# A change to a kernel

A Trainium2 kernel in raw Bass. Each change is traced through the code before it is run; then its result is given, and at the end why.

## The inputs

From the reference program:

~~~python
D_MODEL = 2048
BATCH = 1
SEQ = 256
DEPTH = 1
HEAD_DIM = 64
N_HEADS_TOTAL = D_MODEL // HEAD_DIM
N_HEADS_A = N_HEADS_TOTAL // 4
N_KV_A = N_HEADS_A // 4
N_HEADS_B = N_HEADS_TOTAL // 4
N_HEADS_C = N_HEADS_TOTAL // 2
BLOCK = 128
WINDOW_A = 128
DILATED_PAIRS = ((128, 1), (512, 4), (2048, 16))
N_BUCKETS = 32
T5_MAX_DIST = 2048
D_FF = 256 * (-(-(8 * D_MODEL // 3) // 256))
CONV_WIDTH = 3
EPS = 1e-6
NEG_INF = -1e30
A_Q = N_HEADS_A * HEAD_DIM
A_KV = N_KV_A * HEAD_DIM
B_W = N_HEADS_B * HEAD_DIM
C_W = N_HEADS_C * HEAD_DIM
IN_WIDTH = A_Q + 2 * A_KV + 3 * B_W + 3 * C_W
MIX_WIDTH = A_Q + B_W + C_W
DEPTH_2 = 2
GRID_W = 64
CTX_LEN = 256
N_MIXERS = 2
N_POOL_LAYERS = (DEPTH_2 + N_MIXERS - 1) // N_MIXERS
N_MLA_LAYERS = DEPTH_2 // N_MIXERS
POOL_WIDTH = D_MODEL
POOL_GROUPS = 4
POOL_GROUP_DIM = POOL_WIDTH // POOL_GROUPS
POOL_WINDOWS = (2, 4, 8, 16)
MLA_HEADS = 16
Q_LORA_RANK = 512
KV_LORA_RANK = 512
QK_NOPE_DIM = 128
QK_ROPE_DIM = 64
V_HEAD_DIM = 128
def setup_inputs(seed=0):
    out = dict(first_inputs(seed))
    for name, value in second_inputs(seed + 1).items():
        if name != "x":
            out[name + "_2"] = value
    return out
def setup_inputs(seed=0):
    import zlib
    import numpy as np
    out = dict(_drawn_inputs(seed))
    spreads = {}
    factors = {'a_q_gain': 6.169,
     'a_k_gain': 7.846,
     'a_sinks': 40.955,
     'c_q_gain': 4.794,
     'c_k_gain': 5.183,
     'mix_out_gain': 3.412,
     'ffn_norm': 4.783,
     'conv_b': 4.823,
     'ada_b_2': 35.284,
     'pool_b_grp_2': 64.0,
     'mla_q_norm_2': 34.713,
     'ctx_2': 2.82,
     'pre_norm_2': 5.004,
     'post_norm_2': 8.0,
     'pool_scale_2': 8.0,
     'mla_kv_norm_2': 8.0}
    for name, (base, spread) in spreads.items():
        noise = np.random.default_rng([zlib.crc32(name.encode()), seed]).standard_normal(out[name].shape)
        drawn = base * np.exp(spread * noise) if base else spread * noise
        out[name] = __import__('jax').numpy.asarray(drawn.astype(out[name].dtype))
    for name, factor in factors.items():
        out[name] = (out[name] * factor).astype(out[name].dtype)
    return out
~~~

## The kernel

This version passes the check below. Parts that the changes do not touch are left out, as marked.

~~~python
import math
from contextlib import ExitStack
import numpy as np
import concourse.bass as bass
from concourse import mybir
F32 = mybir.dt.float32
F32R = mybir.dt.float32r
ALU = mybir.AluOpType
ACT = mybir.ActivationFunctionType
AX_X = mybir.AxisListType.X
P = 128
KIB = 1024
# ... lines 13 to 18 left out
HEADS_A, KV_A, HEADS_B, HEADS_C = 8, 2, 8, 16
IN_W = 5376
HEADS = HEADS_A + HEADS_B + HEADS_C
# ... lines 22 to 66 left out
NORM_BEFORE = [sum(q in HSS_OF for q in range(p)) for p in range(len(IN_PANELS) + 1)]
def in_chunks(p):
    return KT * IN_PANELS[p][3] // (CK_T * W)
IN_AT = [sum(in_chunks(q) for q in range(p)) for p in range(len(IN_PANELS) + 1)]
# ... lines 71 to 73 left out
OUT_AT = [IN_AT[-1] + sum(GROUPS[g][1] // CK_T for g, _ in OUT_PANELS[:q]) for q in range(len(OUT_PANELS) + 1)]
# ... lines 75 to 77 left out
S_BEHIND, U_BEHIND, V_BEHIND, M_BEHIND = 1, 3, 4, 5
N_BURSTS = HEADS + M_BEHIND
BURST = ([19 + 3 * k for k in range(8)] + [43 + 5 * k // 2 for k in range(8)] + [63 + 2 * k for k in range(8)]
         + [79 + 23 * k // 12 for k in range(N_BURSTS - 24)])
QK_READY = {0: IN_AT[2], 8: IN_AT[5], 16: IN_AT[8], 24: IN_AT[10]}
STAGE_AT = [max(BURST[max(k - PAIR, 0)] if k >= PAIR else 0, QK_READY[k // 8 * 8]) for k in range(HEADS)]
FIRST_ADA = [20 + 3 * m for m in range(2 * CH)]
FIRST_ADA_TURNS = [47, 72]
GROUP_MEAN_AT = [BURST[12] + 1, BURST[28] + 1, BURST[36] + 1]
# ... lines 87 to 136 left out
def bursts_at(c):
    return [b for b in range(N_BURSTS) if BURST[b] == c]
# ... lines 139 to 179 left out
    before = np.where(i[:, None] < i[None, :], 0.0, NEG)
# ... lines 181 to 204 left out
class Norm:
    def __init__(self, sig, src, xn, stats, hi, lo, nk, scale, shift=None, tmp=None, own_means=False, parts=None, by_panels=None):
# ... lines 207 to 218 left out
        if not own_means:
            sig.rows += sum(b - a for part, (a, b) in enumerate(self.parts) if part != by_panels)
# ... lines 221 to 224 left out
def two_block_kernel(nc, t, out, consts):
    ctx = ExitStack()
    with ctx:
# ... lines 228 to 409 left out
        qk_turned, qk_ready, scored, logits_ready, exp_done, p_turned, pt_ready, pv_done, out_taken = (
            sem(n) for n in ("qk_turned", "qk_ready", "scored", "logits_ready", "exp_done", "p_turned", "pt_ready", "pv_done", "out_taken"))
# ... lines 412 to 592 left out
        def norm_mean(dve, n, part=0):
# ... lines 594 to 599 left out
            else:
                dve.wait_ge(n.squared, n.rows0 + sum(b - a for a, b in n.parts[:part + 1]))
# ... lines 602 to 696 left out
        heads = [Head(k) for k in range(HEADS)]
        N_SOFT = HEADS - HEADS_B
        def headed(b, behind, kinds):
            k = b - behind
            return heads[k] if 0 <= k < HEADS and heads[k].kind in kinds else None
# ... lines 702 to 837 left out
        def _(pool):
# ... lines 839 to 871 left out
            for c in range(N_FIRST):
# ... lines 873 to 878 left out
                for k in range(HEADS):
# ... lines 880 to 893 left out
            yout_roots(1)
        @block.scalar
        def _(act):
            act.dma_start(ident2[:, :], consts["ident"]).then_inc(attn_loaded, 16)
            act.dma_start(attn_rows[:, :], t["attn_norm"][0].rearrange("(r p) -> r p", p=P)).then_inc(attn_loaded, 16)
            for dst, src in ((stick, "stick"), (onehot, "onehot")):
                act.dma_start(dst[:], consts[src]).then_inc(consts_loaded, 16)
            act.dma_start(table[0:N_BUCKETS, :], t["rel_bias_table"]).then_inc(table_loaded, 16)
            act.dma_start(sinks[:, :], bass.AP(t["a_sinks"].tensor, 0, [[0, P], [1, HEADS_A]])).then_inc(table_loaded, 16)
            act.wait_ge(vecs_cleared, 1)
            for (tile, row), n, src in VECS[ACT_VECS]:
                act.dma_start(vec_rows[row:row + n, tile, :], src.rearrange("(r p) -> r p", p=P)).then_inc(vecs_loaded, 16)
            act.sem_inc(yout_taken[0], PAIR)
            act.sem_inc(yout_taken[1], PAIR)
            act.sem_inc(mla_taken, PAIR)
            for s in (x_squared, u_staged[0], u_staged[1], g_hi_done):
                act.sem_inc(s, FREE)
            act.wait_ge(attn_ready, 1)
            x_high(act, 0, 0)
            his(act, 0, 0, 0, 0, 2)
            x_high(act, 0, 1)
            his(act, 0, 0, 0, 2, RING)
            x_high(act, 0, 2)
            x_high(act, 0, 3)
            def take_in(p):
                tile, to, _, width = IN_PANELS[p]
                banks = ps[:, PAIR * first_half(p):PAIR * first_half(p) + TT, :]
                act.wait_ge(chunks_used, used(first_at(IN_AT[p + 1])))
                for i in range(TT):
                    ins = act.activation(proj[tile][:, i, to:to + width], banks[:, i, 0:width], ACT.Identity,
                                         scale=x_stats(0)[2][:, i:i + 1])
                ins.then_inc(proj_taken, 1)
                if p in HSS_OF:
                    w = HSS_OF[p][1] * HD
                    act.wait_ge(proj_taken, p + 1)
                    for i in range(TT):
                        ins = act.activation(banks[:, i, 0:w], banks[:, i, 0:w], ACT.Square, scale=x_stats(0)[2][:, i:i + 1])
                    ins.then_inc(heads_squared, 1)
            def qk_columns(h):
                act.wait_ge(qk_turned, h.n + 1)
                if h.n >= PAIR:
                    act.wait_ge(scored, h.n - PAIR + 1)
                act.activation(qkt[:, h.slot, 0, :], ps[0:HD, 4, 0:SEQ], ACT.Identity,
                               scale=HD ** -0.5 if h.kind == "b" else gqk[:, int(h.kind == "c"):int(h.kind == "c") + 1])
                act.activation(qkt[:, h.slot, 1, :], ps[HD:2 * HD, 4, 0:SEQ], ACT.Identity).then_inc(qk_ready, 1)
            def mix_high(j):
                act.wait_ge(mix_turned, j + 1)
                act.activation(mix_hi[mix_tile(j)], ps[:, 4, SEQ:2 * SEQ], ACT.Identity, scale=col(V_MIX, mix_tile(j)))\
                   .then_inc(mix_hi_done, 1)
            def mix_square(j):
                act.wait_ge(out_taken, 2 * j + 2)
                for i in range(TT):
                    if j or i:
                        act.wait_ge(mix_squared, j * TT + i)
                    act.activation(mix_squares[:, i, :], mixed[:, j % PAIR, i, :], ACT.Square,
                                   accum_out=mix_sums[:, i, mix_tile(j):mix_tile(j) + 1]).then_inc(mix_squared, 1)
            def soft_exp(h):
                act.wait_ge(negmax_ready, h.s + 1)
                if h.s >= PAIR:
                    act.wait_ge(p_turned, h.s - PAIR + 1)
                if h.s >= SMALL:
                    act.wait_ge(recip_ready, h.s - SMALL + 1)
                for i, sl in enumerate((slice(0, P), slice(P, 3 * P))):
                    ins = act.activation(probs[:, h.slot, sl], logits[:, h.slot, sl], ACT.Exp, bias=nm[:, h.small, i:i + 1],
                                         accum_out=sums[:, h.small, i:i + 1])
                    if h.kind == "a":
                        ins = act.activation(esink[:, h.small, i:i + 1], sinks[:, h.member:h.member + 1], ACT.Exp,
                                             bias=nm[:, h.small, i:i + 1])
                ins.then_inc(exp_done, 1)
            def stick_logs(p):
                w = stick_pair(b_w, p)
                act.wait_ge(logits_ready, 2 * p + 2)
                if p >= PAIR:
                    act.wait_ge(pv_done, 2 * (p - PAIR) + 2)
                act.activation(w, stick_pair(b_z, p), ACT.Abs).then_inc(b_abs, 1)
                act.wait_ge(b_abs, p + 1)
                act.activation(w, w, ACT.Exp, scale=-1.0).then_inc(b_exp, 1)
                act.wait_ge(b_exp, p + 1)
                act.activation(w, w, ACT.Ln, bias=1.0).then_inc(b_ln, 1)
            def stick_weights(h):
# ... lines 974 to 986 stand in the diff
                if c < D // W:
                    act.wait_ge(x_loaded[c], 16)
                    panel_squares(act, 0, c, x_squares[:, :])
                if c == CH - 2:
                    act.wait_ge(ext_ready, 2)
                    for to, e, n in ((0, 0, HEADS_A), (HEADS_A, 1, HEADS_C)):
                        act.dma_start(bias_rows[to:to + n, :, :], ext[0:n, e, :].unsqueeze(1).to_broadcast([n, SHIFTS, 3 * P]))\
                           .then_inc(bias_stored, 16)
                if c == CH + 1:
                    act.wait_ge(cols_ready, 4)
                    act.activation(csil[:, :, :].rearrange("p a b -> p (a b)"), cols_of(V_C, 2 * KT), ACT.Silu).then_inc(c_silu, 1)
                for p in range(len(IN_PANELS)):
                    if IN_AT[p + 1] == c + 1:
                        if p == 0:
                            act.wait_ge(x_root, 1)
                        if IN_PANELS[p][0] == TILE_C1:
                            act.wait_ge(bias_stored, 2 * 16)
                        take_in(p)
                for b in bursts_at(c):
                    if headed(b, S_BEHIND, "ac"):
                        soft_exp(headed(b, S_BEHIND, "ac"))
                    if headed(b, S_BEHIND, "b") and b % 2 == 0:
                        stick_logs(b // 2 - 1)
                    if mix_pair(b) is not None:
                        mix_square(mix_pair(b))
                if c + 1 in X_TURN_AT or c + 1 == N_FIRST:
                    n = X_TURN_AT.index(c + 1) if c + 1 in X_TURN_AT else D // W - 1
                    act.wait_ge(attn_added, 8 + n + 1)
                    panel_squares(act, 1, n, x_squares[:, :])
            def stage_u(n, which, used_chunks):
                act.wait_ge(chunks_used, used_chunks)
                act.wait_ge(g_lo_done, FREE + n) if which == 0 else act.wait_ge(gated, FREE + n)
                for i in range(TT):
                    ins = act.activation(ustage[:, which, i, :], ps[:, 2 * which + i, :], ACT.Identity, scale=x_stats(1)[2][:, i:i + 1])
                ins.then_inc(u_staged[which], 1)
            def tap_two(i, which):
                act.wait_ge(u_turned[which], i + 1)
                for m in range(4):
                    ch = i * 4 + which * FT + m
                    ins = act.activation(conv[which][:, m, :], turned_u(m), ACT.Identity,
                                         scale=cols[:, bass.ds(ch + V_CONV[2][0] * P + V_CONV[2][1], 1)],
                                         bias=cols[:, bass.ds(ch + V_CONV_B[0] * P + V_CONV_B[1], 1)])
                ins.then_inc(tap2[which], 1)
            def up_and_gate(n, first, i, order, j0, last):
                step = len(order)
                ahead = lambda j: place(order, j0 + j) + RING
                done = lambda j: i * step + used(first + place(order, j0 + j))
                his(act, first, i, step, ahead(0), ahead(2))
                tap_two(n, 0)
                his(act, first, i, step, ahead(2), ahead(CH))
                act.wait_ge(taps[0], FREE + n * 2 + 2)
                act.activation(conv[0], conv[0], ACT.Silu).then_inc(gate_silu, 1)
                stage_u(n, 1, done(CH))
                if not last:
                    his(act, first, i, step, ahead(CH), ahead(CH + 2))
                tap_two(n, 1)
                if not last:
                    his(act, first, i, step, ahead(CH + 2), ahead(CH + 5))
                act.wait_ge(gated, FREE + n + 1)
                act.activation(g_hi[:, bass.ds(n * 4, 4), :], product[:, :, :], ACT.Copy).then_inc(g_hi_done, 1)
                if not last:
                    his(act, first, i, step, ahead(CH + 5), ahead(2 * CH))
                    stage_u(n + 1, 0, done(2 * CH))
            his(act, C_UP, 0, 0, RING, 1 + RING)
            x_high(act, 1, D // W - 1)
            his(act, C_UP, 0, 0, 1 + RING, CH + RING)
            act.wait_ge(x_root, 2)
            stage_u(0, 0, used(C_UP + CH))
            with act.Fori(0, UP_TURNS) as i:
                for e in range(UP_PAIRS):
                    up_and_gate(i * UP_PAIRS + e, C_UP_LOOP, i, UP_ORDER, e * 2 * CH, False)
            up_and_gate(N_UP - 1, C_UP_LAST, 0, PANEL_ORDER, 0, True)
            act.dma_start(xn4[:, TT:, :], t["ctx_2"][0].rearrange("(t p) d -> p t d", p=P)).then_inc(ctx_loaded, 16)
            step, mid = len(DOWN_ORDER), place(DOWN_ORDER, FT // CK_T) + RING
            for i in range(D // W // 2):
                his(act, C_DOWN, i, step, RING, mid)
                act.wait_ge(ffn_added, i * 2 + PAIR + 1)
                panel_squares(act, 2, i * 2, ps[:, 6, :])
                his(act, C_DOWN, i, step, mid, step)
                if i == D // W // 2 - 1:
# ... lines 1067 to 1196 left out
        def _(dve):
# ... lines 1198 to 1225 left out
            def head_sums(p):
                h0, n = HSS_OF[p]
                dve.wait_ge(heads_squared, NORM_BEFORE[p] + 1)
                v = ps[:, PAIR * first_half(p):PAIR * first_half(p) + TT, 0:n * HD].rearrange("p t (h e) -> p t h e", e=HD)
                dve.reduce_sum(hss[:, :, h0:h0 + n], v, AX_X).then_inc(heads_summed, 1)
            def soft_logits(h):
                row = bias[:, h.bias, :]
                dve.wait_ge(scored, h.n + 1)
                if h.s >= PAIR:
                    dve.wait_ge(exp_done, h.s - PAIR + 1)
                dve.scalar_tensor_tensor(logits[:, h.slot, 0:P], ps[:, 5, 0:P], HD ** 0.5, row[:, P:2 * P], ALU.mult, ALU.add)
                dve.scalar_tensor_tensor(logits[:, h.slot, P:3 * P], ps[:, 5, P:3 * P], HD ** 0.5, row, ALU.mult, ALU.add)\
                   .then_inc(logits_ready, 1)
                dve.wait_ge(logits_ready, h.n + 1)
                dve.reduce_max(mx[:, h.small, 0:1], logits[:, h.slot, 0:P], AX_X)
                dve.reduce_max(mx[:, h.small, 1:2], logits[:, h.slot, P:3 * P], AX_X).then_inc(max_ready, 1)
                dve.wait_ge(max_ready, h.s + 1)
                if h.kind == "a":
                    dve.tensor_scalar(nm[:, h.small, :], mx[:, h.small, :], sinks[:, h.member:h.member + 1], -1.0, ALU.max, ALU.mult)\
                       .then_inc(negmax_ready, 1)
                else:
                    dve.tensor_scalar(nm[:, h.small, :], mx[:, h.small, :], -1.0, None, ALU.mult).then_inc(negmax_ready, 1)
            def stick_logits(h):
                dve.wait_ge(scored, h.n + 1)
                if h.n >= 2 * PAIR:
                    dve.wait_ge(b_weights, h.n - 2 * PAIR + 1)
                dve.tensor_tensor(stick_one(b_z, h), ps[:, 5, 0:3 * P], stick[:, 0:3 * P], ALU.add).then_inc(logits_ready, 1)
            def stick_soft(p):
                w = stick_pair(b_w, p)
                dve.wait_ge(b_ln, p + 1)
                dve.scalar_tensor_tensor(w, stick_pair(b_z, p), 0.0, w, ALU.max, ALU.add).then_inc(b_soft, 1)
            def stick_exponent(h):
                dve.wait_ge(b_summed, h.n + 1)
                dve.tensor_tensor(stick_one(b_z, h), stick_one(b_z, h), ps[:, 6, 0:3 * P], ALU.add).then_inc(b_exponent, 1)
            def soft_turned(h):
                dve.wait_ge(p_turned, h.s + 1)
                if h.s >= PAIR:
                    dve.wait_ge(pv_done, h.n - PAIR + 1)
                dve.tensor_copy(probs_t[:, h.slot, :], ps[:, 6, 0:3 * P]).then_inc(pt_ready, 1)
            def soft_recip(h):
                dve.wait_ge(exp_done, h.s + 1)
                if h.kind == "a":
                    dve.tensor_tensor(sums[:, h.small, :], sums[:, h.small, :], esink[:, h.small, :], ALU.add).then_inc(den_ready, 1)
                    dve.wait_ge(den_ready, h.member + 1)
                dve.reciprocal(recip[:, h.small, :], sums[:, h.small, :]).then_inc(recip_ready, 1)
            def head_taken(h):
                j = h.n // 2
                dve.wait_ge(pv_done, h.n + 1)
                if j >= PAIR:
                    dve.wait_ge(mix_turned, j - PAIR + 1)
                    dve.wait_ge(mix_squared, TT * (j - PAIR + 1))
                to = mixed[:, j % PAIR, :, h.n % 2 * HD:(h.n % 2 + 1) * HD]
                v = ps[:, 7, 0:2 * HD].rearrange("p (a b) -> p a b", a=2)
                if h.kind == "b":
                    dve.tensor_copy(to, v).then_inc(out_taken, 1)
                else:
                    dve.wait_ge(recip_ready, h.s + 1)
                    dve.tensor_tensor(to, v, recip[:, h.small, :].unsqueeze(2).to_broadcast([P, TT, HD]), ALU.mult).then_inc(out_taken, 1)
            def mix_low(j):
                kt = mix_tile(j)
                dve.wait_ge(mix_hi_done, j + 1)
                dve.scalar_tensor_tensor(mix_lo[kt], ps[:, 4, SEQ:2 * SEQ], col(V_MIX, kt), mix_hi[kt].bitcast(F32),
                                         ALU.mult, ALU.subtract).then_inc(mix_lo_done, 1)
            def group_mean(g):
                kt0, n = GROUPS[g]
                total, mean, _ = group_stats(g)
                dve.wait_ge(mix_squared, TT * (4, 12, 16)[g])
                dve.reduce_sum(total, mix_sums[:, :, kt0:kt0 + n], AX_X).then_inc(mix_summed, 1)
                dve.wait_ge(mix_summed, g + 1)
                dve.tensor_scalar(mean, total, 1.0 / (n * P), EPS, ALU.mult, ALU.add).then_inc(mix_mean, 1)
            def add_out(q):
                g, n = OUT_PANELS[q]
                half = first_half(len(IN_PANELS) + q)
                dve.wait_ge(mix_root, g + 1)
                dve.wait_ge(chunks_used, used(first_at(OUT_AT[q + 1])))
                for i in range(TT):
                    v = xres[:, i, n * W:(n + 1) * W]
                    ins = dve.scalar_tensor_tensor(v, ps[:, PAIR * half + i, :], group_stats(g)[2][:, i:i + 1], v, ALU.mult, ALU.add)
                ins.then_inc(attn_added, 1)
            for c in range(N_FIRST):
# ... lines 1306 to 1311 stand in the diff
                            dve.wait_ge(bias_loaded, 16 * P // SHIFTS)
# ... lines 1313 to 1326 stand in the diff
                    take_ada(dve, FIRST_ADA_TURNS.index(c), 7)
                if c in X_TURN_AT:
                    x_low(dve, 1, X_TURN_AT.index(c))
                if c in GROUP_MEAN_AT:
                    group_mean(GROUP_MEAN_AT.index(c))
                if c == RING:
                    vector_columns()
                    x_mean_square(dve, 0)
                if c == CH - 2:
                    bias_rows_ready()
                if c == FIRST_ADA[0]:
                    dve.wait_ge(c_silu, 1)
                for q in range(len(OUT_PANELS)):
                    if OUT_AT[q + 1] == c + 1:
                        add_out(q)
                los(dve, 0, 0, 0, first_at(c) + RING, first_at(c + 1) + RING)
                for b in bursts_at(c - 1):
                    if headed(b, S_BEHIND, "b") and b % 2 == 0:
                        stick_soft(b // 2 - 1)
            def add_panel(done, c, half, col0):
                dve.wait_ge(chunks_used, c)
                v = xres[:, :, bass.ds(col0, W)]
                dve.tensor_tensor(v, ps[:, 2 * half:2 * half + 2, :], v, ALU.add).then_inc(done, 1)
            def older_taps(i, which):
                dve.wait_ge(tap2[which], i + 1)
                for back in (1, 2):
                    vec = V_CONV[2 - back]
                    for m in range(4):
                        ch = i * 4 + which * FT + m
                        ins = dve.scalar_tensor_tensor(conv[which][:, m, back:SEQ], turned_u(m)[:, 0:SEQ - back],
                                                       cols[:, bass.ds(ch + vec[0] * P + vec[1], 1)], conv[which][:, m, back:SEQ],
                                                       ALU.mult, ALU.add)
                    ins.then_inc(taps[which], 1)
                    dve.wait_ge(taps[which], FREE + i * 2 + back)
            def up_and_gate(n, first, i, order, j0, last):
                ahead = lambda j: place(order, j0 + j) + RING
                split = lambda a, b: los(dve, first, i, len(order), a, b, ADA_UP, 1, 1)
                split(ahead(0), ahead(2))
                older_taps(n, 0)
                split(ahead(2), ahead(CH) if last else ahead(CH + 2))
                older_taps(n, 1)
                dve.wait_ge(gate_silu, n + 1)
                dve.tensor_tensor(product[:, :, :], conv[0], conv[1], ALU.mult).then_inc(gated, 1)
                if not last:
                    split(ahead(CH + 2), ahead(CH + 4))
                dve.wait_ge(g_hi_done, FREE + n + 1)
                dve.tensor_tensor(g_lo[:, bass.ds(n * 4, 4), :], product[:, :, :], g_hi[:, bass.ds(n * 4, 4), :].bitcast(F32),
                                  ALU.subtract).then_inc(g_lo_done, 1)
                if not last:
                    split(ahead(CH + 4), ahead(2 * CH))
            los(dve, C_UP, 0, 0, RING, 1 + RING)
            x_low(dve, 1, D // W - 1)
            x_mean_square(dve, 1)
            los(dve, C_UP, 0, 0, 1 + RING, CH + RING)
            with dve.Fori(0, UP_TURNS) as i:
                for e in range(UP_PAIRS):
                    up_and_gate(i * UP_PAIRS + e, C_UP_LOOP, i, UP_ORDER, e * 2 * CH, False)
                take_ada(dve, i + ADA_UP, 5)
            up_and_gate(N_UP - 1, C_UP_LAST, 0, PANEL_ORDER, 0, True)
            n = FT // CK_T
            for i in range(D // W // 2):
                order = DOWN_ORDER
                mid = place(order, DOWN_TURN) + 1 + RING
                end = place(order, n) + RING
                los(dve, C_DOWN, i, len(order), RING, end, ADA_DOWN, 2)
                add_panel(ffn_added, i * len(order) + used(C_DOWN + end - RING), 0, i * 2 * W)
                los(dve, C_DOWN, i, len(order), end, mid, ADA_DOWN, 2)
                take_ada(dve, i * 2 + ADA_DOWN, 5)
                los(dve, C_DOWN, i, len(order), mid, len(order), ADA_DOWN, 2)
                if i == D // W // 2 - 1:
                    norm_mean(dve, n_pool, 0)
                    norm_apply(dve, n_pool, 0)
                los(dve, C_DOWN, i, len(order), len(order), len(order) + RING - 1)
                take_ada(dve, i * 2 + ADA_DOWN + 1, 5)
                add_panel(ffn_added, i * len(order) + used(C_DOWN + len(order)), 1, i * 2 * W + W)
                los(dve, C_DOWN, i, len(order), len(order) + RING - 1, len(order) + RING)
            def scales(layer, pre):
                v = adat[:, layer, 0:2 * KT, :]
                dve.wait_ge(ada_taken, FREE + layer * ADA_PANELS + SHIFT_AND_SCALE)
                dve.tensor_tensor(v, v, cols_of(V_ADA_B[layer], 2 * KT).unsqueeze(2).to_broadcast([P, 2 * KT, 2]), ALU.add)\
# ... lines 1407 to 1606 left out
            dve.wait_ge(kr_hi_done, 1)
            dve.tensor_tensor(kr_lo[:, :, :], ps[:, 4:6, :], kr_hi[:, :, :].bitcast(F32), ALU.subtract).then_inc(kr_lo_done, 1)
            dve.wait_ge(gate_silu5, TT)
            with dve.Fori(0, PAIRS - 1) as i:
                pair_max(i)
                pair_turned(i, (0, 1))
                pair_rope(i + 1)
                los(dve, C_HEADS, i, 4, 2 * RING, 2 * RING + 2)
                pair_gate(i, (0, 1))
                pair_turned(i, (2, 3))
                pair_kn_lo(i + 1)
                pair_gate(i, (2, 3))
                pair_q_lo(i + 1)
                pair_v(i + 1)
                los(dve, C_HEADS, i, 4, 2 * RING + 2, 2 * RING + 4)
                pair_out_lo(i)
            pair_max(PAIRS - 1)
            for ms in ((0, 1), (2, 3)):
                pair_turned(PAIRS - 1, ms)
                pair_gate(PAIRS - 1, ms)
            pair_out_lo(PAIRS - 1)
            dve.wait_ge(gates_loaded, 16 * 3)
            for n in range(D // W):
                los(dve, C_MLA_OUT + n * CH, 0, 0, RING, RING + CH)
                yout_gated(1, n, 2 * (n % 2))
            yout_mean_square(1)
            for i in range(TT):
                yout_join(1, i, xres[:, i, :], xres[:, i, :])
        @block.tensor
        def _(pe):
            pe.sem_inc(chunks_used, RING)
            pe.sem_inc(ada_turned, PAIR)
            def turn_vectors():
                pe.wait_ge(vecs_loaded, 16 * len(VECS[ACT_VECS]))
                pe.wait_ge(more_vecs_loaded, 16 * (len(VECS[POOL_VECS]) + len(GAINS)))
                for v in range(VEC_TILES):
                    mm = pe.transpose(ps[:, v // 4, (v % 4) * P:(v % 4 + 1) * P], vec_rows[:, v, :], ident)
                mm.then_inc(vecs_turned, 1)
            def bias_by_distance():
                pe.wait_ge(consts_loaded, 16 * 2)
                pe.wait_ge(table_loaded, 32)
                pe.wait_ge(consts_set, 3)
                pe.wait_ge(cols_ready, 3)
                pe.matmul(ps[0:HEADS_A, 0, 0:384], table[:, 0:HEADS_A], onehot[:, 0, :], start=True, stop=True)
                pe.matmul(ps[0:HEADS_C, 1, 0:384], table[:, HEADS_A:N_TAB], onehot[:, 1, :], start=True, stop=True).then_inc(ext_done, 1)
            def turn_qk(h):
                pe.wait_ge(staged, h.n * 2 + 2)
                if h.n:
                    pe.wait_ge(qk_ready, h.n)
                for i in range(TT):
                    mm = pe.transpose(ps[:, 4, i * P:(i + 1) * P], stage[:, h.slot, i, :, :].rearrange("p a b -> p (a b)"), ident)
                mm.then_inc(qk_turned, 1)
            def scores(h):
                pe.wait_ge(qk_ready, h.n + 1)
                if h.n:
                    pe.wait_ge(logits_ready, h.n)
                q, k = qkt[:, h.slot, 0, :], qkt[:, h.slot, 1, :]
                if h.kind == "b":
                    pe.matmul(ps[:, 5, 0:2 * P], k[:, 0:P], q, start=True, stop=True)
                    pe.matmul(ps[:, 5, 2 * P:3 * P], k[:, P:2 * P], q[:, P:2 * P], start=True, stop=True).then_inc(scored, 1)
                else:
                    pe.matmul(ps[:, 5, 0:P], q[:, 0:P], k[:, 0:P], start=True, stop=True)
                    pe.matmul(ps[:, 5, P:3 * P], q[:, P:2 * P], k, start=True, stop=True).then_inc(scored, 1)
            def soft_turn(h):
                pe.wait_ge(exp_done, h.s + 1)
                if h.s:
                    pe.wait_ge(pt_ready, h.s)
                else:
                    pe.wait_ge(b_exponent, HEADS_B)
                for b in range(3):
                    mm = pe.transpose(ps[:, 6, b * P:(b + 1) * P], probs[:, h.slot, b * P:(b + 1) * P], ident)
                mm.then_inc(p_turned, 1)
            def stick_sum(h):
                pe.wait_ge(b_soft, h.n // 2 + 1)
                if h.n:
                    pe.wait_ge(b_exponent, h.n)
                w = stick_one(b_w, h)
                pe.matmul(ps[:, 6, 0:3 * P], stick[:, 3 * P:4 * P], w, start=True, stop=False)
                pe.matmul(ps[:, 6, P:2 * P], negones, w[:, 2 * P:3 * P], start=False, stop=True).then_inc(b_summed, 1)
            def head_out(h):
# ... lines 1687 to 1693 stand in the diff
                    pe.wait_ge(b_weights, h.n + 1)
                    weights = stick_one(b_w, h)
                else:
                    pe.wait_ge(pt_ready, h.s + 1)
                    weights = probs_t[:, h.slot, :]
                v = [proj[h.tile][:, i, h.v:h.v + HD] for i in range(TT)]
                pe.matmul(ps[:, 7, 0:HD], weights[:, 0:P], v[0], start=True, stop=True)
                pe.matmul(ps[:, 7, HD:2 * HD], weights[:, P:2 * P], v[0], start=True, stop=False)
                pe.matmul(ps[:, 7, HD:2 * HD], weights[:, 2 * P:3 * P], v[1], start=False, stop=True).then_inc(pv_done, 1)
            def turn_mix(j):
                pe.wait_ge(out_taken, 2 * j + 2)
                pe.wait_ge(qk_ready, min(2 * j + M_BEHIND + 1, HEADS))
                if j:
                    pe.wait_ge(mix_lo_done, j)
                for i in range(TT):
                    mm = pe.transpose(ps[:, 4, (TT + i) * P:(TT + i + 1) * P], mixed[:, j % PAIR, i, :], ident)
                mm.then_inc(mix_turned, 1)
            def burst(b):
                if mix_pair(b) is not None:
                    turn_mix(mix_pair(b))
                elif b < HEADS and b > M_BEHIND + 1:
                    pe.wait_ge(mix_lo_done, mix_pair(b - 1) + 1)
                if b < HEADS:
# ... lines 1717 to 1722 stand in the diff
                    stick_sum(headed(b, U_BEHIND, "b"))
                if headed(b, V_BEHIND, "abc"):
                    head_out(headed(b, V_BEHIND, "abc"))
            def banks_free(p):
                if p < PAIR:
                    if p == 1:
                        pe.wait_ge(ext_ready, 2)
                elif p - PAIR in HSS_OF:
                    pe.wait_ge(heads_summed, NORM_BEFORE[p - PAIR] + 1)
                elif p - PAIR < len(IN_PANELS):
                    pe.wait_ge(proj_taken, p - PAIR + 1)
                else:
                    pe.wait_ge(attn_added, p - PAIR - len(IN_PANELS) + 1)
            def in_chunk(p, j):
                width = IN_PANELS[p][3]
                nk, n = CK_T * W // width, in_chunks(p)
                if p == 0:
                    pe.wait_ge(x_lo_done, j + 1)
                first_chunk(pe, IN_AT[p] + j, j == 0, j == n - 1, j * nk, width, first_half(p),
                            lambda k: h_hi[:, k, :], lambda k: h_lo[:, k, :])
            def out_chunk(q, j):
                kt0, nk = GROUPS[OUT_PANELS[q][0]]
                n = nk // CK_T
                pe.wait_ge(mix_lo_done, MIX_NEEDED[kt0 + j * CK_T + 1])
                first_chunk(pe, OUT_AT[q] + j, j == 0, j == n - 1, kt0 + j * CK_T, W, first_half(len(IN_PANELS) + q),
                            lambda k: mix_hi[k], lambda k: mix_lo[k])
            pe.wait_ge(attn_loaded, 32)
            pe.transpose(ps[:, 0, 0:KT], attn_rows[:, :], ident[0:KT, 0:KT]).then_inc(attn_turned, 1)
            pe.wait_ge(x_loaded[0], 16)
            turn_x(pe, 0, 0)
            for c in range(N_FIRST):
                if c in (1, 3):
                    pe.wait_ge(x_loaded[(c + 1) // 2], 16)
                    turn_x(pe, 0, (c + 1) // 2)
                if c == RING:
                    pe.wait_ge(x_loaded[3], 16)
                    turn_x(pe, 0, 3)
                    pe.wait_ge(attn_ready, 1)
# ... lines 1761 to 1771 stand in the diff
                    n = X_TURN_AT.index(c)
                    pe.wait_ge(attn_added, 8 + n + 1)
                    if n == 0:
                        pe.wait_ge(mix_lo_done, HEADS // 2)
                        pe.wait_ge(pt_ready, N_SOFT)
                        pe.wait_ge(out_taken, HEADS)
                    turn_x(pe, 1, n)
                for p in range(len(IN_PANELS)):
                    if IN_AT[p] <= c < IN_AT[p + 1]:
                        if c == IN_AT[p]:
                            banks_free(p)
                        in_chunk(p, c - IN_AT[p])
                for q in range(len(OUT_PANELS)):
                    if OUT_AT[q] <= c < OUT_AT[q + 1]:
                        if c == OUT_AT[q]:
                            banks_free(len(IN_PANELS) + q)
                        out_chunk(q, c - OUT_AT[q])
            def turn_u(i, which):
                pe.wait_ge(u_staged[which], FREE + i + 1)
                pe.wait_ge(taps[1 - which], FREE + i * 2 + 2 * which)
                for m in range(4):
                    for tok in range(TT):
                        mm = pe.transpose(turned_u(m)[:, tok * P:(tok + 1) * P], ustage[:, which, tok, m * P:(m + 1) * P], ident)
                mm.then_inc(u_turned[which], 1)
            def gate_panel(n, first, i, order, j0, before=None):
                pe.wait_ge(u_staged[0], FREE + n)
                panel_by_tokens(pe, first, i, order, j0, h_hi, h_lo, pair(0), W, before=before)
            def up_panel(n, first, i, order, j0):
                pe.wait_ge(u_staged[1], FREE + n)
                panel_by_tokens(pe, first, i, order, j0, h_hi, h_lo, pair(1), W,
                                before=lambda j: turn_u(n, 0) if j == j0 + 2 else None)
            def first_up(j):
                if j == 1:
                    pe.wait_ge(attn_added, len(OUT_PANELS))
                    turn_x(pe, 1, D // W - 1)
                pe.wait_ge(x_lo_done, CH + j + 1)
            pe.wait_ge(attn_added, len(OUT_PANELS) - 1)
            gate_panel(0, C_UP, 0, PANEL_ORDER, 0, first_up)
            pe.wait_ge(attn_added, len(OUT_PANELS))
            with pe.Fori(0, UP_TURNS) as i:
                for e in range(UP_PAIRS):
                    n, j0 = i * UP_PAIRS + e, e * 2 * CH
                    def before(j):
                        if j == j0 + CH + 2:
                            turn_u(n, 1)
                        if j == UP_TURN:
                            pe.wait_ge(lo_split, i * len(UP_ORDER) + C_UP_LOOP + UP_ORDER.index((True, CH - 1)) + RING + 1)
                            turn_ada(pe, i + ADA_UP, (1,), 5)
                    up_panel(n, C_UP_LOOP, i, UP_ORDER, j0)
                    gate_panel(n + 1, C_UP_LOOP, i, UP_ORDER, j0 + CH, before)
            up_panel(N_UP - 1, C_UP_LAST, 0, PANEL_ORDER, 0)
            turn_u(N_UP - 1, 1)
            n = FT // CK_T
            with pe.Fori(0, D // W // 2) as i:
                def ada_before(j):
                    if j < n and j * CK_T % 4 == 0:
                        pe.wait_ge(g_lo_done, FREE + j * CK_T // 4 + 1)
                    for m, at in enumerate((DOWN_TURN, 2 * n - 1)):
                        if j == at:
                            pe.wait_ge(lo_split, i * len(DOWN_ORDER) + C_DOWN + DOWN_ORDER.index((True, m * CH + CH - 1)) + RING + 1)
                            turn_ada(pe, i * 2 + ADA_DOWN + m, (m,), 5)
                for half in range(2):
                    pe.wait_ge(ffn_added, i * 2 + half + 1)
                    panel_by_tokens(pe, C_DOWN, i, DOWN_ORDER, half * n, g_hi, g_lo, pair(half), W, FT, before=ada_before)
            pe.wait_ge(poolm_loaded, 16)
            streams = [(i, i) for i in range(NT)]
            def pool_group(i, e):
                n, step = i * 2 + e, len(POOL_ORDER)
                ada0 = i * 4 + ADA_POOL + 2 * e
                pe.wait_ge(grouped, FREE + n)
                pe.wait_ge(ada_taken, FREE + ada0)
                panel_by_tokens(pe, C_POOL, i, POOL_ORDER, e * POOL_W, h4_hi, h4_lo, streams, W,
                                before=lambda j: norm_ahead(pe, n_pool, j) if (i, e) == (0, 0) else None)
                def chunk(j, *a):
                    at = C_POOL + place(POOL_ORDER, e * POOL_W + CH + j)
                    by_channels(pe, i * step + at, at % RING, *a, ada_behind(at))
                pe.wait_ge(y_gated, FREE + n * 4)
                for j in range(2):
                    chunk(j, h4_hi, h4_lo, CK_T * j, 4, j == 0, False)
                pe.wait_ge(u_ready, n + 1)
# ... lines 1852 to 2035 left out
~~~

## The check

Each version is built for the chip and then run in the instruction-level simulator with its race detector on. The run must end, and the outputs must be finite and agree with the reference within bounds. A version can fail by a data race, a semaphore race, a deadlock, NaN or inf, wrong values, a read of memory that it has not written, or a refusal by the build. The simulator fills memory that was never written with NaN and refuses most reads of bytes that still belong to an earlier tile.

## Change 1, to the kernel above

~~~diff
--- before.py
+++ after.py
@@ -974,13 +974,14 @@
                 act.wait_ge(b_exponent, h.n + 1)
                 act.activation(stick_one(b_w, h), stick_one(b_z, h), ACT.Exp).then_inc(b_weights, 1)
             for c in range(N_FIRST):
+                for b in bursts_at(c - 1):
+                    if headed(b, U_BEHIND, "b"):
+                        stick_weights(headed(b, U_BEHIND, "b"))
                 for b in bursts_at(c):
                     if b < HEADS:
                         qk_columns(heads[b])
                     if mix_pair(b) is not None:
                         mix_high(mix_pair(b))
-                    if headed(b, U_BEHIND, "b"):
-                        stick_weights(headed(b, U_BEHIND, "b"))
                 if c in X_TURN_AT:
                     x_high(act, 1, X_TURN_AT.index(c))
                 his(act, 0, 0, 0, first_at(c) + RING, first_at(c + 1) + RING)
@@ -1306,6 +1307,13 @@
                 for p in HSS_OF:
                     if IN_AT[p + 1] == c:
                         head_sums(p)
+                for b in bursts_at(c - 1):
+                    if headed(b, U_BEHIND, "ac"):
+                        soft_turned(headed(b, U_BEHIND, "ac"))
+                    if headed(b, U_BEHIND, "b"):
+                        stick_exponent(headed(b, U_BEHIND, "b"))
+                    if headed(b, V_BEHIND, "abc"):
+                        head_taken(headed(b, V_BEHIND, "abc"))
                 for b in bursts_at(c):
                     if headed(b, S_BEHIND, "ac"):
                         if b == HEADS_B + S_BEHIND:
@@ -1313,14 +1321,8 @@
                         soft_logits(headed(b, S_BEHIND, "ac"))
                     if headed(b, S_BEHIND, "b"):
                         stick_logits(headed(b, S_BEHIND, "b"))
-                    if headed(b, U_BEHIND, "ac"):
-                        soft_turned(headed(b, U_BEHIND, "ac"))
-                    if headed(b, U_BEHIND, "b"):
-                        stick_exponent(headed(b, U_BEHIND, "b"))
                     if headed(b, S_BEHIND + 1, "ac"):
                         soft_recip(headed(b, S_BEHIND + 1, "ac"))
-                    if headed(b, V_BEHIND, "abc"):
-                        head_taken(headed(b, V_BEHIND, "abc"))
                     if mix_pair(b) is not None:
                         mix_low(mix_pair(b))
                 if c in FIRST_ADA_TURNS:
@@ -1687,7 +1689,7 @@
                 if h.n:
                     pe.wait_ge(out_taken, h.n)
                 for n, at in enumerate(FIRST_ADA_TURNS):
-                    if BURST[h.n + V_BEHIND] >= at:
+                    if BURST[h.n + V_BEHIND] + 1 >= at:
                         pe.wait_ge(ada_taken, n + 1 + FREE)
                 pe.wait_ge(proj_taken, h.v_panel + 1)
                 if h.kind == "b":
@@ -1717,6 +1719,7 @@
                     turn_qk(heads[b])
                 if headed(b, S_BEHIND, "abc"):
                     scores(headed(b, S_BEHIND, "abc"))
+            def second_burst(b):
                 if headed(b, U_BEHIND, "ac"):
                     soft_turn(headed(b, U_BEHIND, "ac"))
                 if headed(b, U_BEHIND, "b"):
@@ -1761,11 +1764,13 @@
                     turn_vectors()
                 if c == CH - 2:
                     bias_by_distance()
+                for b in bursts_at(c - 1):
+                    second_burst(b)
                 for b in bursts_at(c):
                     burst(b)
                 if c in FIRST_ADA_TURNS:
                     n = FIRST_ADA_TURNS.index(c)
-                    pe.wait_ge(out_taken, sum(BURST[k + V_BEHIND] <= c for k in range(HEADS)))
+                    pe.wait_ge(out_taken, sum(BURST[k + V_BEHIND] < c for k in range(HEADS)))
                     pe.wait_ge(lo_split, FIRST_ORDER.index((True, n * CH + CH - 1)) + RING + 1)
                     turn_ada(pe, n, (n % PAIR,), 7)
                 if c in X_TURN_AT:
~~~

### Trace

1. The hunks in diff order:
- ACT: `stick_weights` moves from `bursts_at(c)` to `bursts_at(c - 1)`, at the loop's start. It touches b_z, b_w, b_exponent and b_weights.
- DVE: `soft_turned`, `stick_exponent` and `head_taken` move to `bursts_at(c - 1)`, ahead of the current burst. They touch banks 6 and 7, probs_t, mixed, pt_ready, b_exponent and out_taken.
- DVE: the old calls are removed.
- PE `head_out`: the guard becomes `BURST[h.n + V_BEHIND] + 1 >= at`, on ada_taken.
- PE `burst`: its tail becomes `second_burst` (soft_turn, stick_sum, head_out).
- PE loop: `second_burst` runs for `bursts_at(c - 1)` before `burst`. The out_taken count before `turn_ada` uses `< c`.

2. The burst schedule, by hand:
- b = 0..7: 19, 22, ..., 40.
- b = 8..15: 43, 45, 48, 50, 53, 55, 58, 60.
- b = 16..23: 63, 65, 67, 69, 71, 73, 75, 77.
- b = 24..36: 79, 80, 82, 84, ..., 102.

No chunk holds two bursts. The last second half falls at 103. N_FIRST is not printed, but `GROUP_MEAN_AT` already uses BURST[36]+1 = 103, and the passing loop must reach that.

3. Does the stick chain close after the move on ACT? For h = 4, `stick_sum` runs at BURST[7]+1 = 41 and waits b_soft 3. DVE's `stick_soft(2)` comes from b = 6, at the end of iteration BURST[6]+1 = 38. DVE `stick_exponent(4)` and ACT `stick_weights(4)` both follow at 41. `stick_logits(7)` at BURST[8] = 43 waits b_weights 4, from head 3, whose weights come at BURST[6]+1 = 38. `stick_logs(3)` at 43 waits pv_done 4, from head 3 at BURST[7]+1 = 41. The stick chain is ordered.

4. Can `soft_exp` block the late `soft_turn`? Take head 12 (s = 4), with `soft_exp` at the end of ACT iteration BURST[13] = 55. It waits p_turned 3, head 10, which PE now turns at the start of chunk 56. ACT issues `his` through `first_at(c + 1) + RING`, plus `qk_columns`, before `soft_exp` in iteration 55, so PE can finish chunk 55. `soft_turn(10)` itself needs exp_done 3 and pt_ready 2, both from earlier work. No cycle appears here.

5. Does mixing keep its order? Pair 3 has its last head, 7, in burst 11 (second half at chunk 51). `turn_mix(3)` belongs to burst 12 at 53; `pe.wait_ge(qk_ready, min(2 * j + M_BEHIND + 1, HEADS))` agrees with b = 2j + 6. It waits `out_taken, 2 * j + 2` = 8, and DVE's `head_taken(7)` is at 51. At the tight place, 79/80, PE issues second_burst(24) before burst(25). This closes on out_taken.

6. What does the altered guard do at the ADA turns, 47 and 72? For at = 47, the burst at 45 gives 46 < 47 with no wait, and the burst at 48 gives 49, after the turn. For at = 72, BURST[20] = 71, belonging to head h.n = 16. The new test is 71 + 1 >= 72, true, so head 16 waits `ada_taken, n + 1 + FREE` with n = 1: FREE + 2.

7. Where does head 16 run relative to that turn? In PE iteration c = 72 the order is:
- `for b in bursts_at(c - 1): second_burst(b)`, with b = 20, issuing `head_out(heads[16])`;
- no `burst`, as 72 holds none;
- `if c in FIRST_ADA_TURNS:` ... `turn_ada(pe, n, (n % PAIR,), 7)` with n = 1.

The wait thus stands ahead of the turn whose taking it needs, on the same queue. The old test was 71 >= 72, false, so no wait was emitted.

8. Could DVE supply the second ada_taken anyway? The bodies of `take_ada` and `turn_ada` are left out. DVE iteration 72, however, reaches `head_taken(heads[16])` first, through `bursts_at(71)`; it has `dve.wait_ge(pv_done, h.n + 1)` = 17. The seventeenth pv_done increment is at the end of `head_out(16)`, behind the blocked PE wait. `take_ada(dve, FIRST_ADA_TURNS.index(c), 7)` for index 1 stands after that wait on DVE. Only index 0, at c = 47, has run, and `scales` counts takings as `FREE + layer * ADA_PANELS + SHIFT_AND_SCALE`, one per panel above FREE. ada_taken therefore stays at FREE + 1.

9. Is the other count sound? `sum(BURST[k + V_BEHIND] < c ...)` at 72 counts k = 0..16, giving 17, so `turn_ada` would even require head 16 taken beforehand. That demand is consistent with the issue order and contradicts only the guard. At 47 it counts bursts 4..9, six heads, all issued by chunk 46.

10. The remaining moved accesses to banks 6 and 7 keep their semaphores. The finding is one certain cycle: PE at head 16 waits for the second ADA taking, DVE waits for head 16's pv_done before that taking, and PE's second turn is behind its own wait. ACT soon stops too. No timing avoids this, and no earlier wrong value was found. The forecast is a hang at chunk 72.

Verdict before the run: it deadlocks (chance of passing: 3 in 100).

### Result

The version deadlocked.

~~~text
DeadlockException: Deadlock detected!
simulate(): machine quiescent with 6 timeline(s) still parked — deadlock:
  Core 0: PE waits for DVE, DVE waits for PE.
  The program has branches, so an instruction said to be still to come may never run.
  Core 0: PE is stuck at I-11182 (EventSemaphore, just before kernel.py:1702): ada_taken (Sem142) is 2 and must be >= 3. DVE I-5925 (TensorScalarPtr, kernel.py:528) would add 1, but comes 3 instructions after I-5921, where DVE is stuck; 14 more instructions would add to it.
  Core 0: DVE is stuck at I-5921 (EventSemaphore, just before kernel.py:1284): pv_done (Sem155) is 16 and must be >= 17. PE I-11185 (Matmult, kernel.py:1704) would add 1, but comes 3 instructions after I-11182, where PE is stuck; 15 more instructions would add to it.
  Core 0: ACT is stuck at I-2913 (Activation, kernel.py:436): chunks_used (Sem106) is 92 and must be >= 93. PE I-11209 (Matmult, kernel.py:511) would add 1, but comes 24 instructions after I-11182, where PE is stuck; 333 more instructions would add to it.
  Core 0: SP is stuck at I-370 (DMACopy, kernel.py:764): lo_split (Sem105) is 96 and must be >= 97. DVE I-5927 (TensorTensor, kernel.py:439) would add 1, but comes 4 instructions after I-5921, where DVE is stuck; 451 more instructions would add to it.
  Core 0: PL is stuck at I-2257 (EventSemaphore, just before kernel.py:867): qk_turned (Sem148) is 21 and must be >= 22. PE I-11214 (Matmult, kernel.py:1659) would add 1, but comes 27 instructions after I-11182, where PE is stuck; 10 more instructions would add to it.
~~~

## Trying a fix

Steps 6 to 8 found it: PE at line 1702 has ada_taken 2, needs 3 (FREE + 2); DVE at 1284 has pv_done 16, needs 17. Head 16, issued in chunk 72 before that chunk's turn, must skip the wait, so the guard needs a strict comparison.

~~~diff
--- before.py
+++ after.py
@@ -1690,5 +1690,5 @@
                     pe.wait_ge(out_taken, h.n)
                 for n, at in enumerate(FIRST_ADA_TURNS):
-                    if BURST[h.n + V_BEHIND] + 1 >= at:
+                    if BURST[h.n + V_BEHIND] + 1 > at:
                         pe.wait_ge(ada_taken, n + 1 + FREE)
                 pe.wait_ge(proj_taken, h.v_panel + 1)
~~~

Head 16 at chunk 72 now goes before the second turn, which still waits for out_taken 17. Head 17, at chunk 74, waits for FREE + 2, and the guard at 47 is unchanged in effect, so bank 7 stays ordered. The stick, soft and mix chains close by hand. The risk left is a fault after chunk 72 in left-out lines, such as Pool's loop or the X turns; it weighs little. Chance of passing: 91 in 100.

The patched version passed the check.

The run confirms that the strict guard ends the deadlock and nothing later fails; the patched version was not run on a chip. It cures the fault: for whole-number chunks the guard equals the one before the change, so only that line's effect is given up. The late halves stay. "So bank 7 stays ordered" rests in part on `turn_ada`'s left-out body, and is likely. The printed code shows no second place to mend.

## Why change 1 failed

A wait must not precede, on its own queue, the work that its increment depends on; the code's issue order decides it. Before the change the late half ran in the burst's own chunk, still ahead of that chunk's turn. The old test would have given the wait to a burst in the turn's own chunk as well, but no burst falls at 47 or 72, so it named exactly the heads issued after the turn.

The chip's semaphores would stay short too, and the Trainium skill's hang page lists unsatisfiable semaphore waits as a cause of hangs. A chip was not run.

The trace in hindsight. Steps 6 to 8 decided it, and they hold. The message's 2 against 3 fits FREE + 1 against FREE + 2 with FREE equal to 1. Step 9's counts of 17 and six recount correctly.

Step 2 is wrong that the last second half falls at 103: `second_burst(36)` has no head to serve, and the last one with work is that of burst 35, at 101. The forecast did not rest on it. Step 2 inferred the reach of N_FIRST, step 5 the form of `mix_pair`, and step 8 the taking per panel; the lines that define them are left out. The message supports step 8. The patched version settles for the checker the doubts of steps 3 to 5 and 10 about the moved halves. Step 4 left the `recip_ready` wait of `soft_exp` untested, since SMALL is not printed.

To carry over. When work is delayed by one iteration and placed ahead of a turn in the same iteration, evaluate each guard at the boundary trip. A wait for that turn's result may be emitted only for work issued after it on the queue.
